# A change to a kernel

A Trainium2 kernel in raw Bass. Each change is traced through the code before it is run; then its result is given, and at the end why.

## The inputs

From the reference program:

~~~python
D_MODEL = 1024
BATCH = 1
SEQ = 256
DEPTH = 2
DA_HEADS = 4
DA_HEAD_DIM = 64
DA_WIDTH = DA_HEADS * 2 * DA_HEAD_DIM
CONV_CH = 512
CONV_WIDTH = 31
SB_HEADS = 8
SB_HEAD_DIM = 64
SB_WIDTH = SB_HEADS * SB_HEAD_DIM
N_BRANCH = 3
Q_BLOCK = 128
ROPE_THETA = 10000.0
MAX_POS_OFFSET = 1024
EPS = 1e-6
NEG_INF = -1e30
IN_SIZES = (DA_WIDTH, DA_WIDTH, DA_WIDTH, 2 * CONV_CH, SB_WIDTH, SB_WIDTH, SB_WIDTH, N_BRANCH * D_MODEL)
IN_COLS = sum(IN_SIZES)
IN_SPLITS = tuple(int(v) for v in np.cumsum(IN_SIZES)[:-1])
N_EXPERTS = 64
TOP_K = 8
N_GROUPS = 8
TOPK_GROUPS = 4
EXPERT_FF = 256
SHARED_FF = 256
ROUTED_SCALE = 2.5
EXPERT_BLOCK = 128
CTX_LEN = 256
GRID_W = 64
N_EVEN = (DEPTH + 1) // 2
N_ODD = DEPTH // 2
M_HEADS = 4
M_HEAD_DIM = D_MODEL // M_HEADS
M_WIDTH = M_HEADS * M_HEAD_DIM
M_CHUNK = 128
M_CONV = 3
P_WINDOWS = (2, 4, 8, 16)
P_GROUPS = len(P_WINDOWS)
P_GROUP_DIM = D_MODEL // P_GROUPS
P_WIDTH = P_GROUPS * P_GROUP_DIM
AB_WIDTH = M_WIDTH + P_WIDTH
def setup_inputs(seed=0):
    out = dict(first_inputs(seed))
    for name, value in second_inputs(seed + 1).items():
        if name != "x":
            out[name + "_2"] = value
    return out
def setup_inputs(seed=0):
    import zlib
    import numpy as np
    out = dict(_drawn_inputs(seed))
    spreads = {}
    factors = {'norm_mix_g': 4.078,
     'qn_g': 5.141,
     'kn_g': 6.735,
     'lam_q1': 4.167,
     'lam_k1': 6.063,
     'subln_g': 4.576,
     'b_dw': 5.315,
     'conv_ln_g': 6.273,
     'conv_ln_b': 8.0,
     'b_proj_b': 5.381,
     'g_pre_2': 3.778,
     'g_post_2': 7.163,
     'ab_mnorm_2': 22.421,
     'ab_pool_scale_2': 8.0,
     'c_sink_2': 64.0,
     'lam_q2': 2.858}
    for name, (base, spread) in spreads.items():
        noise = np.random.default_rng([zlib.crc32(name.encode()), seed]).standard_normal(out[name].shape)
        drawn = base * np.exp(spread * noise) if base else spread * noise
        out[name] = __import__('jax').numpy.asarray(drawn.astype(out[name].dtype))
    for name, factor in factors.items():
        out[name] = (out[name] * factor).astype(out[name].dtype)
    return out
~~~

## The kernel

This version passes the check below. Parts that the changes do not touch are left out, as marked.

~~~python
import math
from contextlib import ExitStack
import numpy as np
import concourse.bass as bass
# ... lines 5 to 10 stand in the diff
P = 128
D = 1024
# ... lines 13 to 16 left out
LAYERS = 2
EXPERTS = 64
# ... lines 19 to 24 stand in the diff
LAM_INIT = [0.8 - 0.6 * math.exp(-0.3 * l) for l in range(LAYERS)]
PAUSE = "pause"
CONST_COLS = {}
def make_consts():
    p = np.arange(P)
    cols = []
    at = [0]
    def add(name, a):
        a = np.asarray(a, np.float32).reshape(P, -1)
        CONST_COLS[name] = (at[0], a.shape[1])
        at[0] += a.shape[1]
        cols.append(a)
# ... lines 37 to 55 left out
    before = np.where(p[:, None] < p[None, :], 0.0, NEG)
    add("before", np.concatenate([before, np.zeros((P, P)), before], 1))
    add("tri_f", np.where(p[:, None] <= p[None, :], 0.0, NEG))
    add("tri_b", np.where(p[:, None] >= p[None, :], 0.0, NEG))
# ... lines 60 to 65 stand in the diff
    t = np.arange(256)
    band = []
# ... lines 68 to 83 left out
class Signal:
    def __init__(self, sem, name, table, ps):
        self.sem, self.name, self.table, self.ps, self.n = sem, name, table, ps, 0
    def __call__(self, *key, ps=None):
        self.n += 1
        if key:
            assert key not in self.table, key
            self.table[key] = (self.sem, self.n)
            self.ps[key] = ps
        return self.sem, 1
    def also(self, *key):
        assert key not in self.table, key
        self.table[key] = (self.sem, self.n)
    def all(self):
        return self.sem, self.n
class Kit:
    def __init__(self, nc, ctx, I, consts, out):
        self.nc, self.ctx, self.I, self.consts, self.out = nc, ctx, I, consts, out
        self.te, self.ac, self.ve, self.gp, self.sp = nc.tensor, nc.scalar, nc.vector, nc.gpsimd, nc.sync
        self.ev, self.ps = {}, {}
        self.pe = Signal(self.sem("matmul_done"), "pe", self.ev, self.ps)
        self.act = Signal(self.sem("act_done"), "act", self.ev, self.ps)
        self.dve = Signal(self.sem("dve_done"), "dve", self.ev, self.ps)
        self.pool = Signal(self.sem("pool_done"), "pool", self.ev, self.ps)
# ... lines 108 to 113 stand in the diff
    def sem(self, name):
        return self.ctx.enter_context(self.nc.semaphore(name))
    def sb(self, name, shape):
        return self.ctx.enter_context(self.nc.sbuf_tensor(name, shape, F32))
    def bank(self, *until, only=None):
        if only is None:
            only = self.rot[self.turn % len(self.rot)]
            self.turn += 1
        for key in self.until[only]:
            sem, value = yield key
            if self.te_seen.get(sem.name, 0) < value:
                self.te.wait_ge(sem, value)
                self.te_seen[sem.name] = value
        self.until[only] = until
        return self.banks[only]
# ... lines 129 to 134 left out
        if self.over or (self.need is not None and self.need not in K.ev):
# ... lines 136 to 142 left out
def run(K, programs, lasting=()):
    programs = [Program(g) for g in programs]
    moved = True
    while moved:
        moved = False
        for p in (*programs, *lasting):
            moved = p.go(K) or moved
    stuck = [p.need for p in programs if not p.over]
    assert not stuck, (stuck, [p.need for p in lasting])
def step(stream):
    got = None
    while True:
        try:
            key = stream.send(got)
# ... lines 157 to 162 left out
    for _ in range(n):
        yield PAUSE
def meet(K, eng, own, name, wait=True):
    K.ev[("end", name, own.name)] = own.all()
    if wait:
        for other in ("pe", "act", "dve", "pool"):
            sem, value = yield ("end", name, other)
            if value > 0 and not (other == "pe" and own.name == "pe"):
                eng.wait_ge(sem, value)
def products(te, o, pairs, first=True, last=True, lax=False):
    for i, (l, r) in enumerate(pairs):
        ins = te.matmul(o, l, r, start=(first and i == 0), stop=(last and i == len(pairs) - 1), skip_group_check=lax)
    return ins
class Arena:
    def __init__(self, K, at=0):
        self.K, self.at = K, at
    def __call__(self, *shape):
        n = int(np.prod(shape))
        a = self.K.ar[:, self.at:self.at + n]
        self.at += n
        assert self.at <= AR_COLS, self.at
        if len(shape) == 2:
            a = a.rearrange("p (a b) -> p a b", a=shape[0])
        if len(shape) == 3:
            a = a.rearrange("p (a b c) -> p a b c", a=shape[0], b=shape[1])
        return a
def memory(K):
    nc, ctx = K.nc, K.ctx
    K.cst = K.sb("cst", [P, K.consts.shape[1]])
    K.ring_t = K.sb("ring", [P, UNITS * UNIT])
    K.xT = K.sb("xT", [P, 8, 512])
    K.hT = K.sb("hT", [P, 4096])
    K.par = K.sb("par", [P, 928])
    K.ar = K.sb("ar", [P, AR_COLS])
    K.banks = [ctx.enter_context(nc.psum_tensor(f"ps{i}", [P, 512], F32)) for i in range(8)]
    K.wdw = [K.sb(f"wdw{l}", [P, 124]) for l in range(LAYERS)]
    K.pmisc = K.sb("pmisc", [P, P])
    K.cosT, K.sinT = K.sb("cosT", [P, 256]), K.sb("sinT", [P, 256])
    K.landed = [K.sem(f"ring_landed{i}") for i in range(UNITS + 1)]
    K.s_more = [[K.sem(f"more_landed{l}{i}") for i in range(2)] for l in range(LAYERS)]
    K.more = [[Signal(K.sem(f"more_{n}{l}"), n, K.ev, K.ps) for n in ("pe", "act", "dve")] for l in range(LAYERS)]
    K.h = K.hT[:, 0:2048].rearrange("p (k t) -> p k t", k=8)
    K.merged = K.hT[:, 2048:4096].rearrange("p (k t) -> p k t", k=8)
    K.ident, K.ones = C(K, "ident"), C(K, "ones")
    at = [0]
# ... lines 208 to 212 left out
    K.craw = col(24).rearrange("p (c k) -> p c k", c=3)
    K.cact = col(24).rearrange("p (c k) -> p c k", c=3)
    K.bmod = [col(48).rearrange("p (j k) -> p j k", j=6) for _ in range(LAYERS)]
    K.bmod2 = [col(24).rearrange("p (j k) -> p j k", j=3) for _ in range(2)]
    K.gmix, K.gffn, K.bprb, K.gpre, K.gpost = [[col(8) for _ in range(2)] for _ in range(5)]
    K.brow = [col(64) for _ in range(LAYERS)]
    K.bgate, K.sink = col(4), col(16)
    K.mods = [col(48).rearrange("p (c j k) -> p c j k", c=1, j=6) for _ in range(LAYERS)]
    K.mods2 = [col(48).rearrange("p (c j k) -> p c j k", c=2, j=3) for _ in range(2)]
    K.neglam, K.sublnS = [[col(1) for _ in range(LAYERS)] for _ in range(2)]
    K.lams, K.lexp = col(4), col(4)
    K.amix, K.affn = [[col(8) for _ in range(LAYERS)] for _ in range(2)]
    K.sc2, K.gt2 = [[col(16).rearrange("p (s k) -> p s k", s=2) for _ in range(2)] for _ in range(2)]
    K.e_x, K.t_x = [[col(MORE) for _ in range(LAYERS)] for _ in range(2)]
    K.e_int = [col(MORE).bitcast(I32) for _ in range(LAYERS)]
    K.n_int = [col(1).bitcast(I32) for _ in range(LAYERS)]
def C(K, name):
    o, n = CONST_COLS[name]
    return K.cst[:, o:o + n]
def k_major(flat, n, k=8):
    return flat[:, 0:k * n].rearrange("p (k n) -> p k n", k=k)
def ring_plan(K):
    I = K.I
# ... lines 236 to 248 left out
    def down(l, e, w2):
# ... lines 250 to 293 left out
    K.loads = []
    for key, units, parts in K.items:
# ... lines 296 to 298 left out
        K.flat[key] = K.ring_t[:, pos * UNIT:(pos + units) * UNIT]
        K.loads.append((key, [x[2] for x in under], [(dst(K.flat[key]), src) for dst, src in parts]))
        pos += units
def sp_program(K):
    sp, landed = K.sp, K.landed
    counts = [0] * len(landed)
    for n, (key, under, parts) in enumerate(K.loads):
# ... lines 306 to 310 left out
        for dst, src in parts:
# ... lines 312 to 319 left out
    arena = Arena(K)
    K.rows, K.lamrow, K.posi = arena(3, P), arena(8, 64), arena(256)
    K.rt0 = arena(1024)
    K.posf, K.ang, K.rn, K.wrap = [arena(256) for _ in range(4)]
    K.xin = K.hT[:, 0:2048].rearrange("p (i d) -> p i d", i=2)
    K.cin = K.hT[:, 2048:4096].rearrange("p (i d) -> p i d", i=2)
    I = K.I
    K.misc, at = [], 0
    K.misc_rows = []
# ... lines 329 to 346 left out
    K.n_rows = at
    K.PM = {k: K.pmisc[:, o:o + n] for k, o, n in K.misc}
def act_params(K):
    ac, I = K.ac, K.I
    def by_feature(v):
        return v.rearrange("(p k) -> p k", k=8)
    def load(dst, src, slow=False):
        K.ac.dma_start(dst, src, allow_slow_non_contiguous=slow).then_inc(K.s_par, 16)
# ... lines 355 to 363 left out
        for dst, n in ((K.gmix, "norm_mix_g"), (K.gffn, "norm_ffn_g"), (K.bprb, "b_proj_b")):
# ... lines 365 to 370 left out
        for dst, n in ((K.gpre, "g_pre_2"), (K.gpost, "g_post_2")):
# ... lines 372 to 377 left out
    for dst, src in K.misc_rows:
        load(dst, src)
def pe_modulation(K, name, l, conds, parts, only=None):
    te, n = K.te, len(conds)
# ... lines 382 to 404 left out
    ac, rt = K.ac, K.rt[name, l]
# ... lines 406 to 416 left out
def dve_modulation(K, name, l, conds, parts, bias, dst, params=False):
    ve, n = K.ve, len(conds)
# ... lines 419 to 433 left out
    te = K.te
# ... lines 435 to 437 left out
    for _ in range(3):
# ... lines 439 to 459 left out
    ac = K.ac
# ... lines 461 to 463 left out
    for _ in range(3):
# ... lines 465 to 483 left out
    ve, own = K.ve, K.dve.all
    mod = dve_modulation(K, "mod", 0, [0], 6, K.bmod[0], K.mods[0], params=True)
    for _ in range(3):
# ... lines 487 to 532 left out
    ac = K.ac
    for k in range(0, 8, 2):
        for key in before(k):
# ... lines 536 to 540 left out
    ac.activation(r, r, ACT.Exp, scale=-0.5).then_inc(*K.act("rstd", tag))
# ... lines 542 to 552 left out
        ins = K.te.matmul(b[:, 0:n], K.ones, sq[:, k, :], start=(k == 0), stop=(k == 7))
    ins.then_inc(*K.pe("norm_sum", tag, ps=b))
def dve_norm(K, tag, c0, n, h, scale, r):
    ve = K.ve
# ... lines 557 to 564 left out
def layer_memory(K):
    arena = Arena(K)
    K.sq8, K.r1 = arena(8, 256), arena(256)
    arena = Arena(K)
    K.qR, K.kR = arena(4, 256), arena(4, 256)
    K.va, K.vc = arena(2, 512), arena(2, 512)
    K.hpad, K.acc = arena(4, 286), arena(4, 256)
    K.qc, K.kc = K.merged[:, 0:4, :], K.merged[:, 4:8, :]
    keep = arena.at
    K.q_raw, K.q_sq, K.q_t1, K.q_r = [[arena(2, 256) for _ in range(2)] for _ in range(4)]
    arena = Arena(K, keep)
    K.oa, K.oc = arena(4, 256), arena(4, 256)
    K.diff = [dict(s=arena(2, 256), a=arena(256), st=arena(8), at=arena(3, P), o=arena(256), r=arena(256))
              for _ in range(2)]
    K.stick_z, K.stick_e = [[arena(384) for _ in range(2)] for _ in range(2)]
    K.lnm, K.lnr = arena(256), arena(256)
    K.rt1 = arena(1024)
    K.ob = K.hpad[:, :, 0:256]
    K.rt = {("mod", 0): K.rt0, ("mod", 1): K.rt1, ("mod2", 0): K.rt1, ("mod2", 1): K.rt1}
    arena = Arena(K)
    K.f_y, K.sg = [arena(256) for _ in range(3)], arena(8, 256)
# ... lines 586 to 701 left out
def dve_projections(K, l):
# ... lines 703 to 719 left out
    for it in range(4):
        turned, pr = (K.qR, K.kR)[it // 2], it % 2
# ... lines 722 to 741 left out
def pool_projections(K, l):
    gp = K.gp
# ... lines 744 to 984 left out
def dve_branches(K, l):
    bias = (lambda name, q: K.bmod[q]) if l == 0 else (lambda name, q: K.bmod2[q])
    dst = (lambda name, q: K.mods[q]) if l == 0 else (lambda name, q: K.mods2[q])
    K.ve.wait_ge(*K.dve.all())
# ... lines 989 to 991 left out
def pe_merge(K, l):
# ... lines 993 to 995 left out
    for br, o in enumerate((K.oa, K.ob, K.oc)):
# ... lines 997 to 1005 left out
        for key in ready[br]:
            te.wait_ge(*(yield key))
# ... lines 1008 to 1059 left out
def pool_merge(K, l):
    K.ev["end", ("branches", l), "pool"] = K.pool.all()
    yield from ()
def moe_memory(K):
# ... lines 1064 to 1083 stand in the diff
        at[0] += n
        return room[:, at[0] - n:at[0]]
# ... lines 1086 to 1090 left out
def pe_moe_start(K, l):
# ... lines 1092 to 1122 left out
    products(te, b[0:64, 128:129], [(K.rep[:, i, :], K.ones[:, 0:1])
                                    for i in range(2)]).then_inc(*K.pe("ranks", l, ps=b))
# ... lines 1125 to 1137 stand in the diff
    ac = K.ac
    yield from act_norm(K, ("ffn", l), 256, 256, K.h, [K.mods[l][:, 0, 3, :]], K.sq8, K.r1,
# ... lines 1140 to 1146 left out
    for i in range(2):
        for q in range(2):
            ac.wait_ge(*(yield ("h_turned", l, i, q)))
            ac.activation(K.hx[:, i, q * 512:(q + 1) * 512], K.ps["h_turned", l, i, q][:, :],
                          ACT.Copy).then_inc(*K.act("hx", l, i, q))
def dve_moe_start(K, l):
    ve, own = K.ve, K.dve.all
    yield from dve_norm(K, ("ffn", l), 256, 256, K.h, [K.affn[l]], K.r1)
    sc, bi, mk, posm, rep = K.sc, K.bi, K.mk, K.posm, K.rep
    s8, gs, rank, cmp1, cmp2, top8, den = K.s8, K.gs8, K.rank, K.cmp1, K.cmp2, K.top8, K.den
    ve.wait_ge(*own())
    ve.wait_ge(*(yield ("scores", l)))
    ve.tensor_tensor(bi, sc, K.brow[l].unsqueeze(1).to_broadcast([P, 2, 64]), ALU.add).then_inc(*K.dve())
# ... lines 1160 to 1163 left out
    ve.tensor_tensor(gs.rearrange("p i g -> p (i g)"), s8[:, :, 0], s8[:, :, 1], ALU.add).then_inc(*K.dve())
    tri8 = C(K, "tri8").rearrange("p (a b) -> p a b", a=8)
    for i in range(2):
# ... lines 1167 to 1172 left out
        ve.tensor_tensor(cmp2[:, i], gb, ga, ALU.is_equal).then_inc(*K.dve())
# ... lines 1174 to 1178 left out
        ve.tensor_reduce(rank[:, i, :], cmp1[:, i], AX, ALU.add).then_inc(*K.dve())
        ve.wait_ge(*own())
        ve.tensor_scalar(gs[:, i, :], rank[:, i, :], 3.5, None, ALU.is_lt).then_inc(*K.dve())
        ve.wait_ge(*own())
        ve.tensor_tensor(mv, bv, ga, ALU.mult).then_inc(*K.dve())
        ve.tensor_scalar(rank[:, i, :], gs[:, i, :], 1.0, 1.0e30, ALU.subtract, ALU.mult).then_inc(*K.dve())
        ve.wait_ge(*own())
        ve.tensor_tensor(mv, mv, rank[:, i, :].unsqueeze(2).to_broadcast([P, 8, 8]), ALU.add).then_inc(*K.dve())
        ve.wait_ge(*own())
        ve.max(top8[:, i, :], mk[:, i, :]).then_inc(*K.dve())
        ve.wait_ge(*own())
        ve.match_replace(rep[:, i, :], top8[:, i, :], mk[:, i, :], -3.0e38).then_inc(*K.dve())
        ve.wait_ge(*own())
        ve.tensor_tensor(rep[:, i, :], mk[:, i, :], rep[:, i, :], ALU.not_equal).then_inc(*K.dve())
    ve.wait_ge(*own())
    ve.tensor_tensor(mk, rep, sc, ALU.mult).then_inc(*K.dve())
    ve.wait_ge(*own())
    ve.tensor_reduce(den, mk, AX, ALU.add).then_inc(*K.dve())
    ve.wait_ge(*own())
    ve.tensor_scalar(den, den, 1e-20, None, ALU.add).then_inc(*K.dve())
    ve.wait_ge(*own())
    ve.reciprocal(den, den).then_inc(*K.dve())
# ... lines 1201 to 1206 stand in the diff
                         ALU.mult).then_inc(*K.dve("shared_g", l, j))
    ve.tensor_tensor(K.below, K.ones, C(K, "from_s"), ALU.subtract).then_inc(*K.dve("chosen", l))
    ve.wait_ge(*(yield ("ranks", l)))
    ps = K.ps["ranks", l]
    ve.scalar_tensor_tensor(posm, ps[:, 0:128].rearrange("p (i e) -> p i e", i=2), 1.0, rep, ALU.add,
                            ALU.mult).then_inc(*K.dve())
    ve.wait_ge(*own())
# ... lines 1214 to 1229 stand in the diff
    b = yield from K.bank(("g", l, p))
    for q in range(2):
# ... lines 1232 to 1240 left out
    for kk in range(8):
        for u in range(2):
            ins = te.matmul(b[BOTH[u], :], K.x_b[:, kk, BOTH[u]], w[u][:, :, kk, :], start=(kk == 0), stop=(kk == 7))
    ins.then_inc(*K.pe("up", l, p, ps=b))
    for u in range(2):
# ... lines 1246 to 1258 stand in the diff
    w = []
    for u in range(2):
        if p < PAIRS:
            te.wait_ge(*(yield ("ring", "down", l, 2 * p + u)))
            w.append(k_major(K.flat["down", l, 2 * p + u], D, 2))
        else:
            w.append(k_major(K.wbuf[u][1], D, 2))
    for q in range(2):
# ... lines 1267 to 1269 left out
        for j in range(2):
            for u in range(2):
                ins = te.matmul(b[BOTH[u], :], K.t_b[:, j * P + u * SLOTS:j * P + (u + 1) * SLOTS],
                                w[u][:, j, q * 512:(q + 1) * 512], start=(j == 0), stop=(j == 1))
        ins.then_inc(*K.pe("down", l, p, q, ps=b))
    for u in range(2):
# ... lines 1276 to 1287 stand in the diff
    b = yield from K.bank(("listed_sums", l), only=4)
    te.wait_ge(*(yield ("list_nb", l)))
    by_e = K.nb[0:64, 0:1].to_broadcast([64, P])
    products(te, b[:, 0:64], [(by_e, K.below[0:64, 0:64])])
# ... lines 1292 to 1298 stand in the diff
            yield from pe_scatter(K, l, p - 1)
        yield from pe_turn(K, l, p)
# ... lines 1301 to 1307 stand in the diff
    K.until = [(("res", l, 7),) for _ in range(8)]
def act_experts(K, l):
    ac = K.ac
    def gathered(p):
        ac.wait_ge(*(yield ("x_ps", l, p, 0)))
        if p > 0:
            ac.wait_ge(*(yield ("up", l, p - 1)))
        ac.activation(K.x_b[:, 0:4, :], K.ps["x_ps", l, p, 0][:, :].rearrange("p (k s) -> p k s", k=4),
                      ACT.Copy).then_inc(*K.act("x", l, p, 0))
    yield from gathered(0)
    for p in range(PAIRS + 1):
# ... lines 1319 to 1321 left out
        ac.activation(K.u_b, K.ps["up", l, p][:, 0:256], ACT.Silu).then_inc(*K.act("silu", l, p))
        if p < PAIRS:
            yield from gathered(p + 1)
        ac.wait_ge(*(yield ("down", l, p, 0)))
        if p > 0:
# ... lines 1327 to 1369 stand in the diff
    e_x, t_x = K.e_x[l], K.t_x[l]
# ... lines 1371 to 1376 left out
    ve.tensor_tensor(K.upto[0:64, :], K.below[0:64, 0:64], K.ident[0:64, 0:64], ALU.add).then_inc(*K.dve("list_nb", l))
# ... lines 1378 to 1381 left out
    ve.tensor_tensor(nrow, se[:, 1, :], se[:, 0, :], ALU.subtract).then_inc(*K.dve())
    ve.tensor_copy(K.n_int[l], se[:, 1, 63:64]).then_inc(*K.dve())
    ve.tensor_scalar(none, iota[:, 0:MORE], se[:, 1, 63:64], 1.0e6, ALU.is_ge, ALU.mult).then_inc(*K.dve())
    yield PAUSE
    ve.tensor_tensor(over, se[:, 1, :].unsqueeze(1).to_broadcast([P, MORE, 64]),
                     iota[:, 0:MORE].unsqueeze(2).to_broadcast([P, MORE, 64]), ALU.is_le).then_inc(*K.dve())
    yield PAUSE
    ve.wait_ge(*own())
    ve.tensor_reduce(e_x, over, AX, ALU.add).then_inc(*K.dve())
    yield PAUSE
    ve.wait_ge(*own())
    ve.tensor_tensor(over, over, nrow.unsqueeze(1).to_broadcast([P, MORE, 64]), ALU.mult).then_inc(*K.dve())
    yield PAUSE
    ve.wait_ge(*own())
    ve.tensor_reduce(t_x, over, AX, ALU.add).then_inc(*K.dve())
    ve.wait_ge(*own())
    ve.tensor_tensor(t_x, iota[:, 0:MORE], t_x, ALU.subtract).then_inc(*K.dve())
    ve.wait_ge(*own())
    ve.tensor_scalar(t_x, t_x, 1.0, float(SLOTS), ALU.add, ALU.mult).then_inc(*K.dve())
    ve.wait_ge(*own())
    ve.tensor_tensor(t_x, t_x, none, ALU.add).then_inc(*K.dve())
    ve.tensor_scalar(e_x, e_x, float(EXPERTS - 1), None, ALU.min).then_inc(*K.dve())
    ve.wait_ge(*own())
    ve.tensor_copy(K.e_int[l], e_x).then_inc(*K.dve("listed", l))
    ve.wait_ge(*own())
    yield PAUSE
def dve_experts(K, l):
    ve = K.ve
    def gathered(p):
        ve.wait_ge(*(yield ("x_ps", l, p, 1)))
        if p > 0:
# ... lines 1413 to 1439 stand in the diff
    a, b = K.wbuf[x % 2]
    for dst, n, k in ((a[:, 0, :], "w1", 8), (a[:, 1, :], "w3", 8), (b, "w2", 2)):
        src = K.I[n][l][bass.ds(e, 1), :, :].rearrange("a (p k) f -> p (a k f)", k=k)
        sp.dma_start(dst, src).then_inc(K.s_more[l][x % 2], 16)
# ... lines 1444 to 1448 left out
def more_blocks(K, l):
    for sig in (K.pe, K.act, K.dve):
        K.sp.wait_ge(*sig.all())
    total = K.nc.values_load(K.n_int[l][0:1, 0:1], min_val=0, max_val=MORE)
# ... lines 1453 to 1459 stand in the diff
                    if eng is not K.te or sig is not pe:
                        eng.wait_ge(*sig.all())
# ... lines 1462 to 1465 left out
    chain(1)
# ... lines 1467 to 1487 stand in the diff
        te.wait_ge(*landed[q])
    for kk in range(8):
        for u in range(2):
            w13 = K.wbuf[u][0].rearrange("p m (k f) -> p m k f", k=8)
            ins = te.matmul(g1[BOTH[u], :], K.x_b[:, kk, BOTH[u]], w13[:, :, kk, :], start=(kk == 0), stop=(kk == 7))
# ... lines 1493 to 1501 stand in the diff
        for j in range(2):
            for u in range(2):
                w2 = k_major(K.wbuf[u][1], D, 2)
                ins = te.matmul(bank[BOTH[u], :], K.t_b[:, j * P + u * SLOTS:j * P + (u + 1) * SLOTS],
                                w2[:, j, q * 512:(q + 1) * 512], start=(j == 0), stop=(j == 1))
# ... lines 1507 to 1515 stand in the diff
    g0, g1, o0, o1 = K.banks[4:8]
    ac.wait_ge(*(yield ("b_x_ps", l, x, 0)))
    ac.activation(K.x_b[:, 0:4, :], g0[:, :].rearrange("p (k s) -> p k s", k=4), ACT.Copy).then_inc(*act("b_x", l, x, 0))
    ac.wait_ge(*(yield ("b_up", l, x)))
    ac.activation(K.u_b, g1[:, 0:256], ACT.Silu).then_inc(*act("b_silu", l, x))
    ac.wait_ge(*(yield ("b_down", l, x, 0)))
    ac.activation(K.o_b[:, 0:512], o0[:, :], ACT.Copy).then_inc(*act("b_o", l, x, 0))
# ... lines 1523 to 1545 stand in the diff
    K.sq8b, K.r1b = arena(8, 512), arena(512)
    arena = Arena(K)
# ... lines 1548 to 1556 left out
    keep = arena.at
# ... lines 1558 to 1581 left out
def dve_scales2(K, l):
# ... lines 1583 to 1586 left out
    K.ve.wait_ge(*K.dve.all())
# ... lines 1588 to 1611 left out
def act_scan(K):
# ... lines 1613 to 1615 left out
    ac.activation(K.g16[0:16, :], K.ps["g16_ps",][0:16, :], ACT.Copy).then_inc(*K.act("g16"))
# ... lines 1617 to 1622 left out
    for d in range(2):
        if d == 1:
            ac.wait_ge(*(yield ("scan_turned", 0)))
        ac.wait_ge(*K.act.all())
# ... lines 1627 to 2006 left out
def pool_heads(K):
    gp = K.gp
# ... lines 2009 to 2011 left out
def pe_project_norm(K, tag, n, pairs, sq):
# ... lines 2013 to 2016 left out
    for k in range(8):
        b = yield from K.bank(("pn_y", tag, k))
        products(te, b[:, 0:n], pairs(k)).then_inc(*K.pe("pn_ps", tag, k, ps=b))
        if k > 0:
            te.wait_ge(*(yield ("pn_sq", tag, k - 1)))
            te.matmul(tot[:, 0:n], K.ones, sq[(k - 1) % 2], start=(k == 1), stop=False,
                      skip_group_check=True).then_inc(*K.pe("pn_add", tag, k - 1))
    te.wait_ge(*(yield ("pn_sq", tag, 7)))
    te.matmul(tot[:, 0:n], K.ones, sq[1], start=False, stop=True,
              skip_group_check=True).then_inc(*K.pe("pn_add", tag, 7, ps=tot))
# ... lines 2027 to 2073 left out
def pe_attention_start(K):
    te, h = K.te, K.h2
    hx = h[:, :, 256:512]
# ... lines 2077 to 2144 left out
def pe_gate_z(K):
    te, hx = K.te, K.h2[:, :, 256:512]
# ... lines 2147 to 2281 left out
def dve_attention(K):
# ... lines 2283 to 2285 left out
    for i in range(2):
        for k0 in (0, 4):
            ve.wait_ge(*(yield ("out_turned", i, k0)))
            dst = K.xo[:, i, :].rearrange("p (d k) -> p k d", k=8)[:, k0:k0 + 4, :]
# ... lines 2290 to 2317 left out
    yield from meet(K, K.ve, K.dve, ("experts", l))
def pool_layer(K, l):
# ... lines 2320 to 2325 stand in the diff
    yield from pe_heads(K)
    yield from pe_about(K)
# ... lines 2328 to 2347 left out
def build(nc, I, consts, out):
    with ExitStack() as ctx:
# ... lines 2350 to 2357 left out
        loads = Program(sp_program(K))
        run(K, [pe_start(K), act_start(K), dve_start(K)], [loads])
# ... lines 2360 to 2366 stand in the diff
w_proj_a w_dw b_dw conv_ln_g conv_ln_b w_proj_b b_proj_b w_proj_c w_out w_router b_router w1 w3 w2 ws1 ws3 ws2
c_2 ctx_2 c_ctx_2 w_mod_2 b_mod_2 g_pre_2 g_post_2 ab_w_in_2 ab_b_gate_2 ab_conv_2 ab_mnorm_2 ab_pool_w_2
# ... lines 2369 to 2385 left out
~~~

## The check

Each version is built for the chip and then run in the instruction-level simulator with its race detector on. The run must end, and the outputs must be finite and agree with the reference within bounds. A version can fail by a data race, a semaphore race, a deadlock, NaN or inf, wrong values, a read of memory that it has not written, or a refusal by the build. The simulator fills memory that was never written with NaN and refuses most reads of bytes that still belong to an earlier tile.

## Change 1, to the kernel above

~~~diff
--- before.py
+++ after.py
@@ -5,6 +5,7 @@
 from concourse import mybir
 F32 = mybir.dt.float32
 I32 = mybir.dt.int32
+U32 = mybir.dt.uint32
 ALU = mybir.AluOpType
 ACT = mybir.ActivationFunctionType
 AX = mybir.AxisListType.X
@@ -19,6 +20,7 @@
 PAIRS = EXPERTS // 2
 SLOTS = 64
 MORE = 32
+NO_TOKEN = 4096.0
 LN_EXP = "natural_log_exp_and_others"
 AR_COLS = 15976
 BOTH = (slice(0, SLOTS), slice(SLOTS, P))
@@ -60,6 +62,8 @@
     inv = (np.float32(10000.0) ** (-np.arange(0, 64, 2, dtype=np.float32) / np.float32(64))).astype(np.float32)
     add("inv", inv[p % 32][:, None])
     add("iota", np.broadcast_to(np.arange(64)[None, :], (P, 64)))
+    add("token", p[:, None] + np.array([[0.0, P]]) - NO_TOKEN)
+    add("token_row", np.broadcast_to((np.arange(256) - NO_TOKEN)[None, :], (P, 256)))
     add("eps", np.full((P, 1), EPS))
     a8 = np.arange(8)
     add("tri8", np.broadcast_to((a8[None, :] < a8[:, None]).astype(np.float32).reshape(1, 64), (P, 64)))
@@ -108,6 +112,7 @@
         self.s_c, self.s_x = self.sem("cond_landed"), self.sem("x_landed")
         self.s_par, self.s_out = self.sem("params_landed"), self.sem("out_written")
         self.n_par = 0
+        self.n_gather = [0, 0]
         self.until = [() for _ in range(8)]
         self.rot, self.turn, self.te_seen = list(range(8)), 0, {}
         self.items, self.flat = [], {}
@@ -1064,20 +1069,28 @@
     arena = Arena(K)
     K.mk, K.posm = arena(2, 64), arena(2, 64)
     K.count, K.below = arena(1), arena(P)
+    K.tok_w = arena(2, 64, 2)
+    K.slot, K.slot_row = arena(PAIRS + 1, 2), arena(PAIRS + 1).bitcast(U32)
     keep = arena.at
     K.sc, K.bi, K.rep = arena(2, 64), arena(2, 64), arena(2, 64)
     K.s8, K.gs8, K.rank = arena(16, 8), arena(2, 8), arena(2, 8)
     K.cmp1, K.cmp2 = arena(2, 8, 8), arena(2, 8, 8)
     K.top8, K.den = arena(2, 8), arena(2)
+    arena = Arena(K, keep + 1024)
+    K.f_s, K.wT = [arena(2, P) for _ in range(2)], [arena(256) for _ in range(2)]
+    K.u_b, K.g_b, K.o_b, K.t_b = arena(256), arena(256), arena(1024), arena(256)
+    K.more_one, K.more_at, K.more_tok_w = arena(2, 64), arena(2, 2), arena(2, 2, 2)
+    K.more_pick = arena(2, 2, 2 * 64)
+    K.wbuf = [[arena(2, 2048), arena(2048)], [arena(2, 2048), K.hT[:, 0:2048]]]
     arena = Arena(K, keep)
-    K.f_s, K.f_w = [arena(2, P) for _ in range(2)], [arena(2, P) for _ in range(2)]
-    K.x_b, K.u_b, K.g_b, K.o_b, K.t_b = arena(8, P), arena(256), arena(256), arena(1024), arena(512)
-    K.more_one, K.more_at = arena(2, 64), None
-    K.more_pick = arena(2, 2, 2 * 64)
-    K.more_at = arena(2, 4)
-    K.wbuf = [[arena(2, 2048), arena(2048)], [arena(2, 2048), K.hT[:, 0:2048]]]
+    K.x_b = arena(8, P)
     K.gs, K.ss = [K.ar[:, n:n + 512].rearrange("p (j t) -> p j t", j=2) for n in (AR_COLS - 1024, AR_COLS - 512)]
     K.hx = K.hT[:, 2048:4096].rearrange("p (i d) -> p i d", i=2)
+    K.x_g = [K.hT[:, 2048:3072], K.hT[:, 3072:4096]]
+    K.y_s = K.hT[:, 0:2048].rearrange("p (i d) -> p i d", i=2)
+    K.hx_rows = K.nc.dram_tensor("hx_rows", (256, D), F32).ap()
+    K.s_hx, K.s_gather = K.sem("hx_rows_kept"), [K.sem(f"gathered{i}") for i in range(2)]
+    K.s_beyond = [K.sem(f"beyond_gathered{l}") for l in range(LAYERS)]
     room = K.wbuf[0][0].rearrange("p a n -> p (a n)")
     at = [0]
     def take(n):
@@ -1125,13 +1138,12 @@
     w2 = k_major(K.flat["down", l, EXPERTS], D, 2)
     te.wait_ge(*(yield ("ring", "down", l, EXPERTS)))
     te.wait_ge(*(yield ("shared_g", l, 1)))
-    for k in range(8):
-        if k % 2 == 0:
-            yb = yield from K.bank(only=k // 2)
-        o = yb[:, (k % 2) * 256:(k % 2) * 256 + 256]
+    for n in range(4):
+        i, q = divmod(n, 2)
+        yb = yield from K.bank(only=n)
         for j in range(2):
-            ins = te.matmul(o, w2[:, j, k::8], K.gs[:, j, :], start=(j == 0 and k % 2 == 0), stop=False,
-                            skip_group_check=True)
+            ins = te.matmul(yb[:, :], K.gs[:, j, i * P:(i + 1) * P], w2[:, j, q * 512:(q + 1) * 512], start=(j == 0),
+                            stop=False, skip_group_check=True)
     ins.then_inc(*K.pe("shared_down", l))
     K.pe.also("used", "down", l, EXPERTS)
 def act_moe_start(K, l):
@@ -1201,6 +1213,9 @@
     ve.wait_ge(*own())
     for i in range(2):
         ve.tensor_scalar(mk[:, i, :], mk[:, i, :], den[:, i:i + 1], 2.5, ALU.mult, ALU.mult).then_inc(*K.dve())
+        ve.tensor_copy(K.tok_w[:, i, :, 0], C(K, "token")[:, i:i + 1].to_broadcast([P, 64])).then_inc(*K.dve())
+    ve.wait_ge(*own())
+    ve.tensor_copy(K.tok_w[:, :, :, 1], mk).then_inc(*K.dve())
     for j in range(2):
         ve.wait_ge(*(yield ("shared_silu", l, j)))
         ve.tensor_tensor(K.gs[:, j, :], K.ss[:, j, :], K.ps["shared_up", l, j][:, 256:512],
@@ -1214,16 +1229,23 @@
     ve.tensor_scalar(posm, posm, -1.0, None, ALU.add).then_inc(*K.dve("places", l))
     ve.tensor_copy(K.count[0:64, :], ps[0:64, 128:129]).then_inc(*K.dve("count", l))
     ve.wait_ge(*own())
-def pe_gather(K, l, p):
+def pe_slots(K, l, p, b, at):
     te, s = K.te, K.f_s[p % 2]
+    te.wait_ge(*(yield ("select", l, p)))
+    for u in range(2):
+        for i in range(2):
+            r = K.tok_w[:, i, 2 * p + u, :] if p < PAIRS else K.more_tok_w[:, u, i, :]
+            ins = te.matmul(b[BOTH[u], at:at + 2], s[:, i, BOTH[u]], r, start=(i == 0), stop=(i == 1))
+    ins.then_inc(*K.pe("slot_ps", l, p, ps=b[:, at:at + 2]))
+def pe_gathered(K, l, p):
+    te = K.te
     for q in range(2):
         b = yield from K.bank(("x", l, p, q))
         if q == 0:
-            te.wait_ge(*(yield ("select", l, p)))
+            te.wait_ge(*(yield ("gathered", l, p)))
         for k in range(4):
             c = (4 * q + k) * P
-            for i in range(2):
-                ins = te.matmul(b[:, k * P:(k + 1) * P], K.hx[:, i, c:c + P], s[:, i, :], start=(i == 0), stop=(i == 1))
+            ins = te.transpose(b[:, k * P:(k + 1) * P], K.x_g[p % 2][:, c:c + P], K.ident)
         ins.then_inc(*K.pe("x_ps", l, p, q, ps=b))
 def pe_up(K, l, p):
     te = K.te
@@ -1246,13 +1268,13 @@
         if p < PAIRS:
             K.pe.also("used", "up", l, 2 * p + u)
 def pe_turn(K, l, p):
-    te, w = K.te, K.f_w[p % 2]
-    b = yield from K.bank(("t", l, p))
+    te = K.te
+    b = yield from (K.bank(("t", l, p), ("slot", l, p + 2)) if p + 2 <= PAIRS else K.bank(("t", l, p)))
+    if p + 2 <= PAIRS:
+        yield from pe_slots(K, l, p + 2, b, 256)
     te.wait_ge(*(yield ("g", l, p)))
     for j in range(2):
-        te.transpose(b[:, j * P:(j + 1) * P], K.g_b[:, j::2], K.ident)
-    for i in range(2):
-        ins = te.transpose(b[:, 256 + i * P:256 + (i + 1) * P], w[:, i, :], K.ident)
+        ins = te.transpose(b[:, j * P:(j + 1) * P], K.g_b[:, j::2], K.ident)
     ins.then_inc(*K.pe("turned", l, p, ps=b))
 def pe_down(K, l, p):
     te = K.te
@@ -1276,12 +1298,13 @@
         if p < PAIRS:
             K.pe.also("used", "down", l, 2 * p + u)
 def pe_scatter(K, l, p):
-    te, yb = K.te, K.banks[0:4]
+    te = K.te
+    te.wait_ge(*(yield ("w_turned", l, p)))
     for q in range(2):
         te.wait_ge(*(yield ("o", l, p, q)))
-    for k in range(8):
-        ins = te.matmul(yb[k // 2][:, (k % 2) * 256:(k % 2) * 256 + 256], K.o_b[:, k::8], K.t_b[:, 256:512], start=False,
-                        stop=False, skip_group_check=True)
+        for i in range(2):
+            ins = te.matmul(K.banks[2 * i + q][:, :], K.wT[p % 2][:, i * P:(i + 1) * P], K.o_b[:, q * 512:(q + 1) * 512],
+                            start=False, stop=False, skip_group_check=True)
     ins.then_inc(*K.pe("scattered", l, p))
 def pe_listing(K, l):
     te = K.te
@@ -1292,7 +1315,10 @@
     products(te, b[:, 64:128], [(by_e, K.upto[0:64, :])]).then_inc(*K.pe("list_sums", l, ps=b))
 def pe_experts(K, l):
     K.rot, K.turn = [4, 5, 6, 7], 0
-    yield from pe_gather(K, l, 0)
+    b = yield from K.bank(("slot", l, 0), ("slot", l, 1))
+    for p in range(2):
+        yield from pe_slots(K, l, p, b, 2 * p)
+    yield from pe_gathered(K, l, 0)
     for p in range(PAIRS + 1):
         yield from pe_up(K, l, p)
         if p > 0:
@@ -1301,7 +1327,7 @@
         if p == 4:
             yield from pe_listing(K, l)
         if p < PAIRS:
-            yield from pe_gather(K, l, p + 1)
+            yield from pe_gathered(K, l, p + 1)
         yield from pe_down(K, l, p)
     yield from pe_scatter(K, l, PAIRS)
     K.rot, K.turn = list(range(8)), 0
@@ -1327,43 +1353,49 @@
             ac.wait_ge(*(yield ("scattered", l, p - 1)))
         ac.activation(K.o_b[:, 0:512], K.ps["down", l, p, 0][:, :], ACT.Copy).then_inc(*K.act("o", l, p, 0))
 def dve_select(K, l, p):
-    ve, s, w = K.ve, K.f_s[p % 2], K.f_w[p % 2]
+    ve, s = K.ve, K.f_s[p % 2]
     iota = C(K, "iota")
     if p >= 2:
-        ve.wait_ge(*(yield ("x_ps", l, p - 2, 1)))
-        ve.wait_ge(*(yield ("turned", l, p - 2)))
+        ve.wait_ge(*(yield ("slot_ps", l, p - 2)))
     if p == PAIRS:
-        choose(K, K.dve, (K.posm, K.mk, K.e_x[l], K.t_x[l]), 0, s, w, K.more_one,
-               K.more_pick.rearrange("p b a (i e) -> p b a i e", i=2), K.more_at)
-        K.dve.also("select", l, p)
-        return
-    for u in range(2):
-        e = 2 * p + u
-        for i in range(2):
-            at = K.posm[:, i, e:e + 1]
-            ins = ve.tensor_scalar(s[:, i, BOTH[u]], iota, at, None, ALU.is_equal).then_inc(*K.dve())
-            ve.tensor_scalar(w[:, i, BOTH[u]], iota, at, K.mk[:, i, e:e + 1], ALU.is_equal,
-                             ALU.mult).then_inc(*K.dve())
+        choose(K, K.dve, (K.posm, K.mk, K.e_x[l], K.t_x[l]), 0, s)
+    else:
+        for u in range(2):
+            for i in range(2):
+                ve.tensor_scalar(s[:, i, BOTH[u]], iota, K.posm[:, i, 2 * p + u:2 * p + u + 1], None,
+                                 ALU.is_equal).then_inc(*K.dve())
     K.dve.also("select", l, p)
-def choose(K, dve, lists, x0, s, w, one, pick, at):
+def slot_rows(K, dve, p, ps):
+    K.ve.tensor_copy(K.slot[:, p, :], ps).then_inc(*dve())
+    return K.ve.tensor_scalar(K.slot_row[:, p:p + 1], ps[:, 0:1], NO_TOKEN, None, ALU.add).then_inc(*dve())
+def dve_slots(K, l, p):
+    K.ve.wait_ge(*(yield ("slot_ps", l, p)))
+    slot_rows(K, K.dve, p, K.ps["slot_ps", l, p])
+    K.dve.also("slot", l, p)
+def weights_turned(K, dve, p, w):
+    K.ve.wait_ge(*dve.all())
+    K.ve.tensor_scalar(w, C(K, "token_row"), K.slot[:, p, 0:1], K.slot[:, p, 1:2], ALU.is_equal, ALU.mult).then_inc(*dve())
+def choose(K, dve, lists, x0, s):
     ve, iota = K.ve, C(K, "iota")
+    one, at = K.more_one, K.more_at
+    pick = K.more_pick.rearrange("p b a (i e) -> p b a i e", i=2)
     posm, mk, e_x, t_x = lists
     for b in range(2):
         x, n = x0 + b, slice(b * SLOTS, (b + 1) * SLOTS)
         ve.tensor_scalar(one[:, b], iota, e_x[:, x:x + 1], None, ALU.is_equal).then_inc(*dve())
+        ve.tensor_copy(K.more_tok_w[:, b, :, 0], C(K, "token")).then_inc(*dve())
         for a, src in enumerate((posm, mk)):
             ve.wait_ge(*dve.all())
             ve.tensor_tensor(pick[:, b, a], src, one[:, b].unsqueeze(1).to_broadcast([P, 2, 64]),
                              ALU.mult).then_inc(*dve())
             ve.wait_ge(*dve.all())
-            ve.tensor_reduce(at[:, b, 2 * a:2 * a + 2], pick[:, b, a], AX, ALU.add).then_inc(*dve())
+            dst = at[:, b, :] if a == 0 else K.more_tok_w[:, b, :, 1]
+            ve.tensor_reduce(dst, pick[:, b, a], AX, ALU.add).then_inc(*dve())
         ve.wait_ge(*dve.all())
-        ve.tensor_scalar(at[:, b, 0:2], at[:, b, 0:2], t_x[:, x:x + 1], None, ALU.subtract).then_inc(*dve())
+        ve.tensor_scalar(at[:, b, :], at[:, b, :], t_x[:, x:x + 1], None, ALU.subtract).then_inc(*dve())
         ve.wait_ge(*dve.all())
         for i in range(2):
             ve.tensor_scalar(s[:, i, n], iota, at[:, b, i:i + 1], None, ALU.is_equal).then_inc(*dve())
-            ve.tensor_scalar(w[:, i, n], iota, at[:, b, i:i + 1], at[:, b, 2 + i:3 + i], ALU.is_equal,
-                             ALU.mult).then_inc(*dve())
 def dve_listing(K, l):
     ve, own, iota = K.ve, K.dve.all, C(K, "iota")
     nb, t1, se, none, nrow, over = K.nb, K.t1, K.se, K.none, K.nrow, K.over
@@ -1413,27 +1445,55 @@
             ve.wait_ge(*(yield ("up", l, p - 1)))
         ve.tensor_copy(K.x_b[:, 4:8, :], K.ps["x_ps", l, p, 1][:, :].rearrange("p (k s) -> p k s",
                                                                                k=4)).then_inc(*K.dve("x", l, p, 1))
-    ve.wait_ge(*(yield ("hx", l, 1, 1)))
-    yield from dve_select(K, l, 0)
+    for p in range(2):
+        yield from dve_select(K, l, p)
+    for p in range(2):
+        yield from dve_slots(K, l, p)
+    yield from dve_select(K, l, 2)
     yield from gathered(0)
     listing = dve_listing(K, l)
     for p in range(PAIRS + 1):
+        if p + 2 <= PAIRS:
+            yield from dve_slots(K, l, p + 2)
         ve.wait_ge(*(yield ("silu", l, p)))
         if p > 0:
             ve.wait_ge(*(yield ("turned", l, p - 1)))
         ve.tensor_tensor(K.g_b, K.u_b, K.ps["up", l, p][:, 256:512], ALU.mult).then_inc(*K.dve("g", l, p))
-        if p < PAIRS:
-            yield from dve_select(K, l, p + 1)
+        if p >= 2:
+            ve.wait_ge(*(yield ("scattered", l, p - 2)))
+        weights_turned(K, K.dve, p, K.wT[p % 2])
+        K.dve.also("w_turned", l, p)
         ve.wait_ge(*(yield ("turned", l, p)))
         if p > 0:
-            ve.wait_ge(*(yield ("scattered", l, p - 1)))
-        ve.tensor_copy(K.t_b, K.ps["turned", l, p][:, :]).then_inc(*K.dve("t", l, p))
+            ve.wait_ge(*(yield ("down", l, p - 1, 1)))
+        ve.tensor_copy(K.t_b, K.ps["turned", l, p][:, 0:256]).then_inc(*K.dve("t", l, p))
         if 4 <= p < 10:
             yield from step(listing)
+        if p + 3 <= PAIRS:
+            yield from dve_select(K, l, p + 3)
         if p < PAIRS:
             yield from gathered(p + 1)
         ve.wait_ge(*(yield ("down", l, p, 1)))
+        if p > 0:
+            ve.wait_ge(*(yield ("scattered", l, p - 1)))
         ve.tensor_copy(K.o_b[:, 512:1024], K.ps["down", l, p, 1][:, :]).then_inc(*K.dve("o", l, p, 1))
+def pool_experts(K, l):
+    gp = K.gp
+    for i in range(2):
+        for q in range(2):
+            gp.wait_ge(*(yield ("hx", l, i, q)))
+    gp.dma_start(K.hx_rows.rearrange("(i p) d -> p i d", i=2), K.hx).then_inc(K.s_hx, 16)
+    gp.wait_ge(K.s_hx, 16 * (l + 1))
+    for p in range(PAIRS + 1):
+        gp.wait_ge(*(yield ("slot", l, p)))
+        if p >= 2:
+            gp.wait_ge(*(yield ("x_ps", l, p - 2, 1)))
+        fetch_rows(K, p, K.x_g[p % 2]).then_inc(K.s_gather[p % 2], 16)
+        K.n_gather[p % 2] += 16
+        K.ev["gathered", l, p] = (K.s_gather[p % 2], K.n_gather[p % 2])
+def fetch_rows(K, p, dst):
+    return K.gp.indirect_dma_start(dst, None, K.hx_rows, bass.IndirectOffsetOnAxis(ap=K.slot_row[:, p:p + 1], axis=0),
+                                   bounds_check=255, oob_is_err=False)
 def sp_load_more(K, l, x):
     sp, e_int = K.sp, K.e_int[l]
     e = sp.value_load(e_int[0:1, x:x + 1], min_val=0, max_val=EXPERTS - 1)
@@ -1453,7 +1513,7 @@
     def chain(q):
         with K.nc.If(total > 2 * q):
             landed = [sp_load_more(K, l, x) for x in (2 * q, 2 * q + 1)]
-            run(K, [pe_beyond(K, l, 2 * q, landed), act_beyond(K, l, 2 * q), dve_beyond(K, l, 2 * q)])
+            run(K, [pe_beyond(K, l, 2 * q, landed), act_beyond(K, l, 2 * q), dve_beyond(K, l, 2 * q), pool_beyond(K, l, 2 * q)])
             pe, act, dve = K.more[l]
             for eng, own in ((K.te, None), (K.ac, act), (K.ve, dve), (K.gp, None), (K.sp, None)):
                 for sig in (pe, act, dve):
@@ -1467,21 +1527,20 @@
     for eng in (K.te, K.ac, K.ve, K.gp, K.sp):
         for x in range(2):
             eng.wait_ge(*K.ev["more_w", l, x])
-def beyond_tiles(K):
-    pick = K.o_b[:, 0:512].rearrange("p (b a i e) -> p b a i e", b=2, a=2, i=2)
-    one = K.f_s[1].rearrange("p i n -> p (i n)")[:, 0:P].rearrange("p (b n) -> p b n", b=2)
-    at = K.f_w[1][:, 0, 0:8].rearrange("p (b n) -> p b n", b=2)
-    return K.f_s[0], K.f_w[0], one, pick, at
 def pe_beyond(K, l, x, landed):
-    te, pe = K.te, K.more[l][0]
-    s, w = beyond_tiles(K)[0:2]
+    te, pe, s = K.te, K.more[l][0], K.f_s[0]
     g0, g1, o0, o1 = K.banks[4:8]
     te.wait_ge(*(yield ("b_select", l, x)))
+    for u in range(2):
+        for i in range(2):
+            ins = te.matmul(g0[BOTH[u], 0:2], s[:, i, BOTH[u]], K.more_tok_w[:, u, i, :], start=(i == 0), stop=(i == 1))
+    ins.then_inc(*pe("b_slot_ps", l, x))
+    te.wait_ge(*(yield ("b_slot", l, x)))
+    te.wait_ge(*(yield ("b_gathered", l, x)))
     for q, b in enumerate((g0, o0)):
         for k in range(4):
             c = (4 * q + k) * P
-            for i in range(2):
-                ins = te.matmul(b[:, k * P:(k + 1) * P], K.hx[:, i, c:c + P], s[:, i, :], start=(i == 0), stop=(i == 1))
+            ins = te.transpose(b[:, k * P:(k + 1) * P], K.x_g[0][:, c:c + P], K.ident)
         ins.then_inc(*pe("b_x_ps", l, x, q))
     for q in range(2):
         te.wait_ge(*(yield ("b_x", l, x, q)))
@@ -1493,9 +1552,7 @@
     ins.then_inc(*pe("b_up", l, x))
     te.wait_ge(*(yield ("b_g", l, x)))
     for j in range(2):
-        te.transpose(g0[:, j * P:(j + 1) * P], K.g_b[:, j::2], K.ident)
-    for i in range(2):
-        ins = te.transpose(g0[:, 256 + i * P:256 + (i + 1) * P], w[:, i, :], K.ident)
+        ins = te.transpose(g0[:, j * P:(j + 1) * P], K.g_b[:, j::2], K.ident)
     ins.then_inc(*pe("b_turned", l, x))
     te.wait_ge(*(yield ("b_t", l, x)))
     for q, bank in enumerate((o0, o1)):
@@ -1507,9 +1564,9 @@
         ins.then_inc(*pe("b_down", l, x, q))
     for q in range(2):
         te.wait_ge(*(yield ("b_o", l, x, q)))
-    for k in range(8):
-        ins = te.matmul(K.banks[k // 2][:, (k % 2) * 256:(k % 2) * 256 + 256], K.o_b[:, k::8], K.t_b[:, 256:512],
-                        start=False, stop=False, skip_group_check=True)
+        for i in range(2):
+            ins = te.matmul(K.banks[2 * i + q][:, :], K.wT[0][:, i * P:(i + 1) * P], K.o_b[:, q * 512:(q + 1) * 512],
+                            start=False, stop=False, skip_group_check=True)
     ins.then_inc(*pe("b_scattered", l, x))
 def act_beyond(K, l, x):
     ac, act = K.ac, K.more[l][1]
@@ -1523,23 +1580,44 @@
 def dve_beyond(K, l, x):
     ve, dve = K.ve, K.more[l][2]
     g0, g1, o0, o1 = K.banks[4:8]
-    s, w, one, pick, at = beyond_tiles(K)
-    choose(K, dve, (K.posm, K.mk, K.e_x[l], K.t_x[l]), x, s, w, one, pick, at)
+    choose(K, dve, (K.posm, K.mk, K.e_x[l], K.t_x[l]), x, K.f_s[0])
     dve.also("b_select", l, x)
+    ve.wait_ge(*(yield ("b_slot_ps", l, x)))
+    slot_rows(K, dve, PAIRS, g0[:, 0:2])
+    dve.also("b_slot", l, x)
+    weights_turned(K, dve, PAIRS, K.wT[0])
     ve.wait_ge(*(yield ("b_x_ps", l, x, 1)))
     ve.tensor_copy(K.x_b[:, 4:8, :], o0[:, :].rearrange("p (k s) -> p k s", k=4)).then_inc(*dve("b_x", l, x, 1))
     ve.wait_ge(*(yield ("b_silu", l, x)))
     ve.tensor_tensor(K.g_b, K.u_b, g1[:, 256:512], ALU.mult).then_inc(*dve("b_g", l, x))
     ve.wait_ge(*(yield ("b_turned", l, x)))
-    ve.tensor_copy(K.t_b, g0[:, :]).then_inc(*dve("b_t", l, x))
+    ve.tensor_copy(K.t_b, g0[:, 0:256]).then_inc(*dve("b_t", l, x))
     ve.wait_ge(*(yield ("b_down", l, x, 1)))
     ve.tensor_copy(K.o_b[:, 512:1024], o1[:, :]).then_inc(*dve("b_o", l, x, 1))
-def dve_residual(K, l):
+def pool_beyond(K, l, x):
+    K.gp.wait_ge(*(yield ("b_slot", l, x)))
+    fetch_rows(K, PAIRS, K.x_g[0]).then_inc(K.s_beyond[l], 16)
+    K.ev["b_gathered", l, x] = (K.s_beyond[l], 8 * x)
+def act_sum(K, l):
+    for i in range(2):
+        K.ac.activation(K.y_s[:, i, 0:512], K.banks[2 * i][:, :], ACT.Copy).then_inc(*K.act("y", l, i, 0))
+    yield from ()
+def pe_sum(K, l):
     for k in range(8):
-        o = K.banks[k // 2][:, (k % 2) * 256:(k % 2) * 256 + 256]
-        x = K.xT[:, k, 256:512]
+        b = K.banks[4 + k // 2]
+        for i in range(2):
+            if k == 0:
+                for q in range(2):
+                    K.te.wait_ge(*(yield ("y", l, i, q)))
+            ins = K.te.transpose(b[:, (k % 2) * 256 + i * P:(k % 2) * 256 + (i + 1) * P], K.y_s[:, i, k::8], K.ident)
+        ins.then_inc(*K.pe("y_turned", l, k))
+def dve_sum(K, l):
+    for i in range(2):
+        K.ve.tensor_copy(K.y_s[:, i, 512:1024], K.banks[2 * i + 1][:, :]).then_inc(*K.dve("y", l, i, 1))
+    for k in range(8):
+        K.ve.wait_ge(*(yield ("y_turned", l, k)))
+        o, x = K.banks[4 + k // 2][:, (k % 2) * 256:(k % 2) * 256 + 256], K.xT[:, k, 256:512]
         K.ve.scalar_tensor_tensor(x, o, K.mods[l][:, 0, 5, k:k + 1], x, ALU.mult, ALU.add).then_inc(*K.dve("res", l, k))
-    yield from ()
 def second_memory(K):
     K.h2 = K.hT[:, :].rearrange("p (k t) -> p k t", k=8)
     arena = Arena(K)
@@ -2320,6 +2398,7 @@
     yield from meet(K, K.gp, K.pool, ("before", l), wait=l == 0)
     yield from pool_projections(K, l)
     yield from pool_merge(K, l)
+    yield from pool_experts(K, l)
     yield from meet(K, K.gp, K.pool, ("experts", l))
 def pe_second(K):
     yield from pe_pools(K)
@@ -2360,7 +2439,7 @@
         for l in range(LAYERS):
             run(K, [pe_layer(K, l), act_layer(K, l), dve_layer(K, l), pool_layer(K, l)], [loads])
             more_blocks(K, l)
-            run(K, [dve_residual(K, l)])
+            run(K, [pe_sum(K, l), act_sum(K, l), dve_sum(K, l)])
         run(K, [pe_second(K), act_second(K), dve_second(K), pool_second(K)], [loads])
         assert loads.over, loads.need
 _INS = """x c positions w_mod b_mod norm_mix_g norm_ffn_g w_in qn_g kn_g lam_q1 lam_k1 lam_q2 lam_k2 subln_g
~~~

### Trace

1. The diff, hunk by hunk.
- Adds `U32`, `NO_TOKEN = 4096.0`, constants `token`, `token_row`, counter `n_gather`.
- `moe_memory`: new `tok_w`, `slot`, `slot_row`, `wT`, `more_tok_w`; `x_b` moves to `keep`; `x_g` aliases `K.hx`; `y_s` is `hT[:, 0:2048]`; DRAM `hx_rows`; semaphores `s_hx`, `s_gather`, `s_beyond`.
- Shared down projection: token-major output, bank `n = 2i+q`.
- `dve_moe_start`: fills `tok_w`.
- `pe_slots`, `pe_gathered`, `pe_turn`, `pe_scatter`, `pe_experts`: slot matmuls, transposes of gathered rows, scatter through `wT`.
- `dve_select`, `slot_rows`, `dve_slots`, `weights_turned`, `choose`, `dve_experts`: reordered, new waits.
- `pool_experts`, `fetch_rows`: copy of `hx` to DRAM, indirect gathers.
- Beyond path: `pool_beyond`, key `b_gathered`, `beyond_tiles` removed.
- `act_sum`, `pe_sum`, `dve_sum` replace `dve_residual`.

2. Arena space. Before `keep`: 128+128+1+128+256+66+33 = 740. From `keep + 1024` = 1764: `f_s` 512, `wT` 512, `u_b`/`g_b`/`o_b`/`t_b` 1792, `more_*` 128+4+8+512 = 652, giving 5232. `wbuf` adds 4096+2048+4096 = 10240, ending at 15472 columns = 61888 bytes, against 15976 columns = 63904 bytes. The assert holds. `gs` starts at 14952 and overlaps `wbuf[1][0]` (11376 to 15472); the old layout ended at 385+1024+3072+648+10240 = 15369 and overlapped too. `gs` is last read by `shared_down`; the wait before the first load into `wbuf` is left out. The constants grow by 258 columns; the SBUF total cannot be formed.

3. Build-time order. PE first asks `bank(("slot",l,0),("slot",l,1))` (bank 4), then `select` 0, 1. DVE gives `select` 0, 1, `slot` 0, 1, `select` 2 (needs `slot_ps` 0). Pool needs `slot` 0, gives `gathered` 0. `pe_gathered(0)` takes banks 5, 6, `pe_up(0)` bank 7, `pe_turn(0)` bank 4 after `slot` 0 and 1. DVE at p=0 needs `slot_ps` 2, issued in `pe_turn(0)` before the wait on `g` 0. At p=30, `pe_slots(32)` needs `select` 32, issued at DVE p=29. No cycle appears.

4. PSUM in `pe_experts`, first bank. `pe_slots(0)` writes bank 4 columns 0:2 and `pe_slots(1)` columns 2:4. Could the DVE read of `slot_ps` 0 meet the second write? `dve_slots(0)` waits only on `slot_ps` 0, and PE issues `pe_slots(1)` after `select` 1, which DVE has already produced. So DVE may read columns 0:2 while PE writes 2:4. The Trainium skill, "PSUM — Partial Sum Buffer", states that different columns of one bank and quadrant still collide. This is possible on some schedules.

5. PSUM in `pe_turn`. Slot p+2 is written at columns 256:258 of `b`, and DVE reads it in `dve_slots(p+2)`. The transposes into columns 0:256 wait on `("g", l, p)`, which DVE issues after `dve_slots`, on the counting `dve` semaphore. The bank's reuse waits on both `t` and `slot`. Ordered.

6. `weights_turned` reads `slot[:, p]` as pointer scalars after `wait_ge(*dve.all())`. `wT[p%2]` reuse waits on `scattered` p-2; `pe_scatter` waits on `w_turned`. `t_b` reuse now waits on `("down", l, p-1, 1)`, its last reader. These close.

7. Gathers and empty slots. An empty slot gives matmul value 0, so `slot_row` = 4096 > 255 and the row is skipped by `oob_is_err=False`. The destination keeps earlier finite contents, since `x_g` aliases `hx`, written by ACT. `wT` compares `token_row` (−4096 to −3841) with 0 and gives zero weight. The first gather overwrites `hx` only after `gp.wait_ge(K.s_hx, 16*(l+1))`. Reuse of `x_g[p%2]` waits on `x_ps` p-2, q=1. Each `s_gather` slot has one DMA in flight; values are 16, 32, ... per parity. Sound.

8. `pool_beyond` semaphore count. `chain(1)` starts the chain, so q = 1, 2, ... and x = 2, 4, ... Each block adds 16 to `s_beyond[l]`; after block q the total is 16q = 8x. x=2 waits for 16, x=4 for 32. `b_gathered` therefore matches the full count. The next gather waits on `b_slot` of the next block, and the barrier at the end of a block covers PE's reads of `x_g[0]`. The recursion lines are left out.

9. Beyond path, bank `g0`. PE writes `g0[:, 0:2]`, DVE reads after `b_slot_ps`, PE waits on `b_slot` before its transposes. `wT[0]` is written before `b_x` q=1 on the same counting semaphore, which PE awaits. Ordered.

10. `act_sum` and first half of `dve_sum`. They read banks 0, 2 (ACT) and 1, 3 (DVE), with no wait of their own. After the layer `meet` ACT and DVE have waited on PE's last increment, and each beyond block ends with waits on `pe`. `y_s` aliases `wbuf[1][1]`; all engines wait on `more_w`. Ordered.

11. `pe_sum` against the second half of `dve_sum`. `pe_sum` uses `b = K.banks[4 + k // 2]` directly, without `K.bank`. k=0 writes bank 4 columns 0:256, increments `y_turned` 0. k=1 writes bank 4 columns 256:512 with no wait at all, since the only waits sit under `if k == 0`. `dve_sum` at k=0 waits on `y_turned` 0 and reads `banks[4][:, 0:256]` on all 128 partitions. Is the k=1 write ordered with this read? DVE's wait covers only k=0's transposes; PE never waits on `("res", l, 0)`. Nothing orders them. The same holds for k=2/3 in bank 5, 4/5 in bank 6, 6/7 in bank 7. The DVE read is released as PE goes on to k=1, so the two tend to overlap in time. By the rule cited in step 4 this is a bank conflict between a TensorE write and a VectorE read on the same bank and quadrants, on every layer, unconditionally. The removed `dve_residual` had no PE writer beside it.

12. Operand legality. The fp32 transposes write fp32 PSUM; `tensor_scalar` reads one PSUM input and writes `U32` in SBUF; `token_row` uses two fp32 pointer scalars of equal dtype. The indirect DMA is issued from GpSimd with SBUF and DRAM operands only. The Trainium skill does not say whether a `U32` offset or an internal DRAM source is refused.

13. `x_b` now overlays `sc`, `rep`, `den`. ACT's first write follows `x_ps` 0, which follows the gather, `slot` 0, and so all earlier DVE work and PE's `ranks`. Covered by that chain.

14. Values. Shared down gives bank 2i+q as tokens by features; the scatter adds `wT.T @ o_b` there with `start=False` after `start=(j == 0)` set each whole bank. `y_s[:, i, k::8]` transposed matches the earlier `k::8` feature order. Consistent.

15. Weighing. Build, counts and values hold on the printed lines. Two unordered PE-write and DVE-read pairs share a bank: step 4 at the start of the experts in layer 0, and step 11, unordered on every schedule, four times a layer. Both are PSUM bank conflicts, and step 4 comes first in program order. The forecast is a data race.

Verdict before the run: it fails with a data race (chance of passing: 25 in 100).

### Result

The version failed with a data race.

~~~text
PsumBankConflict: PSUM bank conflict (core 0): DVE READ(ps4) and the earlier PE WRITE(ps4) both use PSUM bank 4, partitions 0-31, and nothing orders them: the earlier instruction is PE instruction #1130 and engine DVE is only synchronized with PE instructions through #1128.
Prior Instruction I-2883 :  PE Matmult out=[dt.float32@ps4_set+2:[[512, 64], [1, 2]]] in=[dt.float32@ar_set+517:[[15976, 128], [1, 2]], dt.float32@ar_set+2148:[[15976, 128], [1, 64]]] start_tensor_calc=False stop_tensor_calc=True tile_size=(128, 64) tile_position=(0, 0) 
Current Instruction I-2888 : DVE TensorCopy wait:S[matmul_done]>=197 out=[dt.float32@ar_set+641:[[15976, 128], [1, 2]]] in=[dt.float32@ps4_set:[[512, 128], [1, 2]]]  update:S[dve_done]++1
~~~

## Trying a fix

Step 4 found this. PE #1130, writing `ps4_set+2`, is the `i == 1`, `u == 0` matmul of `pe_slots(1)`; DVE's copy into `ar_set+641` is `slot[:, 0, :]`, synchronized only through #1128. Step 11's pairs in `pe_sum` and `dve_sum` need the same ordering.

~~~diff
--- before.py
+++ after.py
@@ -1319,4 +1319,5 @@
     for p in range(2):
         yield from pe_slots(K, l, p, b, 2 * p)
+        K.te.wait_ge(*(yield ("slot", l, p)))
     yield from pe_gathered(K, l, 0)
     for p in range(PAIRS + 1):
@@ -1616,5 +1617,5 @@
         K.ve.tensor_copy(K.y_s[:, i, 512:1024], K.banks[2 * i + 1][:, :]).then_inc(*K.dve("y", l, i, 1))
     for k in range(8):
-        K.ve.wait_ge(*(yield ("y_turned", l, k)))
+        K.ve.wait_ge(*(yield ("y_turned", l, k + 1 - k % 2)))
         o, x = K.banks[4 + k // 2][:, (k % 2) * 256:(k % 2) * 256 + 256], K.xT[:, k, 256:512]
         K.ve.scalar_tensor_tensor(x, o, K.mods[l][:, 0, 5, k:k + 1], x, ALU.mult, ALU.add).then_inc(*K.dve("res", l, k))
~~~

PE now issues `pe_slots(1)` only after both DVE reads of slot 0, which need only `slot_ps` 0, so no cycle arises. In `dve_sum` each read waits for the odd transpose of its bank, and PE never waits back. Bank rotation, increments and space are unchanged. The remaining risk is a fault hidden until now, chiefly in the indirect gathers or left-out lines; a pass is likelier than not. Chance of passing: 77 in 100.

The patched version passed the check.

The run confirms the ordering of the reported pair in the simulator; the patched version was not run on a chip. The `dve_sum` hunk was not tested alone. Both cure their pairs and keep the change. Two of the overlaps that end are the faults themselves: slot 0's read with `pe_slots(1)`, and an even `k`'s read with the next transposes. The wait at p = 1 is more than needed: `pe_turn(0)` already waits for `slot` 1 before reusing the bank. It also ends the overlap of slot 1's read with the transposes of `pe_gathered(0)`, which write other banks.

## Why change 1 failed

The rule that decides both pairs is in the Trainium skill, "PSUM — Partial Sum Buffer": a TensorE write and a VectorE read on one bank and 32-partition quadrant collide even at disjoint columns.

Before the change, `pe_gather` raised `x_ps` after its last write to the bank, and `dve_residual` read banks 0 to 3 with no PE program beside it.

On a chip an overlap raises `PSUM_COLLISION`, and the reader can get wrong slot data.

The trace in hindsight. Step 4 found the reported pair, and step 15 put it first. Its "possible on some schedules" holds for an overlap in time. Step 15 calls only step 11's pairs unordered on every schedule, but step 4's pair is too: the message rests on that missing order, not on a measured overlap. Step 15 places it in layer 0, but the same lines run in each layer. The failing run did not reach step 11's fault; the patched version orders it by making each read wait for the odd `k` of its bank. Steps 2, 8 and 10 rested partly on left-out lines. The patched version leaves step 12's `U32` offset and `hx_rows` unchanged, so the build accepts them.

To carry over. When two TensorE outputs are packed into one PSUM bank at different columns, check that the semaphore the reader waits on rises after the last TensorE write to that bank and quadrant, not after the reader's own columns, or that each later TensorE write there waits for the read, as the transposes in `pe_beyond` wait on `b_slot`. The same order is needed between any two of TensorE, ScalarE and VectorE on one bank and quadrant, two reads included.
